# A change to a kernel

A Trainium2 kernel in raw Bass. Each change is traced through the code before it is run; then its result is given, and at the end why.

## The inputs

From the reference program:

~~~python
D_MODEL = 1024
BATCH = 1
SEQ = 256
DEPTH = 2
GRID_W = 64
CTX_LEN = 256
N_BRANCH = 4
BR_W = 512
A_HEADS = 4
A_DQK = 64
A_DV = 2 * A_DQK
A_QBLOCK = 128
ROPE_BASE = 10000.0
HY_W = BR_W
HY_ORDER = 2
HY_SHORT = 3
HY_BANDS = 16
HY_EMB = 1 + 2 * HY_BANDS
HY_HID = 64
HY_MIN_DECAY = math.log(1e-2) / 1.5
HY_MAX_DECAY = math.log(1e-2) / 0.3
FN_W = BR_W
FN_GROUPS = 4
DN_HEADS = 4
DN_DK = 128
DN_DV = 128
DN_SHORT = 3
DN_CHUNK = 64
D_FF = 4 * D_MODEL
EPS = 1e-6
OFF_AQ = 0
OFF_AK = OFF_AQ + A_HEADS * 2 * A_DQK
OFF_AV = OFF_AK + A_HEADS * 2 * A_DQK
OFF_HY = OFF_AV + A_HEADS * A_DV
OFF_FN = OFF_HY + (HY_ORDER + 1) * HY_W
OFF_DN = OFF_FN + FN_W
OFF_DZ = OFF_DN + DN_HEADS * (2 * DN_DK + DN_DV)
OFF_DA = OFF_DZ + DN_HEADS * DN_DV
OFF_DB = OFF_DA + 2 * DN_HEADS
N_IN = OFF_DB + 2 * DN_HEADS
kernel_name = 'hybrid_diffattn_hyena_fnet_gdn_dit'
F32 = jnp.float32
~~~

The reference program's inputs, by name, type and shape:

~~~text
x: float32 [1, 256, 1024]
c: float32 [1, 1024]
ctx: float32 [1, 256, 1024]
c_ctx: float32 [1024]
w_ada: float32 [2, 1024, 6144]
b_ada: float32 [2, 6144]
norm1: float32 [2, 1024]
norm2: float32 [2, 1024]
w_in: float32 [2, 1024, 5648]
attn_qk_gain: float32 [2, 2, 64]
attn_lambda: float32 [2, 4, 64]
attn_subln: float32 [2, 128]
hy_conv: float32 [2, 3, 1536]
hy_w1: float32 [2, 33, 64]
hy_b1: float32 [2, 64]
hy_freq: float32 [2, 2, 64]
hy_w2: float32 [2, 64, 64]
hy_b2: float32 [2, 64]
hy_w3: float32 [2, 64, 2048]
hy_bias: float32 [2, 2, 512]
dn_conv: float32 [2, 3, 1536]
dn_a_log: float32 [2, 2, 4]
dn_dt_bias: float32 [2, 2, 4]
dn_norm: float32 [2, 128]
w_gate: float32 [2, 4, 1024, 1024]
w_branch: float32 [2, 4, 512, 1024]
w_o: float32 [2, 1024, 1024]
w_mlp1: float32 [2, 1024, 4096]
w_mlp2: float32 [2, 4096, 1024]
~~~

## The kernel

This version passes the check below. Parts that the changes do not touch are left out, as marked.

~~~python
import math
from contextlib import ExitStack
import numpy as np
import concourse.bass as bass
from concourse import mybir
F32 = mybir.dt.float32
F32R = mybir.dt.float32r
ALU = mybir.AluOpType
ACT = mybir.ActivationFunctionType
AX = mybir.AxisListType.X
P = 128
D = 1024
KD = D // P
L = 256
T = 2 * L
# ... lines 16 to 20 left out
N_BRANCH = 4
# ... lines 22 to 25 left out
STRIP = 256
KS = 4
RAW = 4
RING = 2
UNITS = 4
WORK = 4
MODS = 48
ATT, HY, FN, DN = range(N_BRANCH)
TABLE = {}
def constant_table():
    parts = []
# ... lines 37 to 96 left out
def build(nc, x, c, ctx, c_ctx, w_ada, b_ada, norm1, norm2, w_in, attn_qk_gain, attn_lambda, attn_subln,
# ... lines 98 to 100 left out
    with es:
# ... lines 102 to 106 left out
        xT = sb("xT", [P, KD, T])
# ... lines 108 to 114 left out
        rstd = sb("rstd", [P, T])
        rows_of[1] = rstd[:, 0:2 * P].rearrange("p (a c) -> p a c", a=2)
        tmp = sb("tmp", [P, 2, T])
# ... lines 118 to 162 left out
        ident, ones = const("ident"), const("ones")
        gates_T = rstd[0:16, :]
        eps, one = const("eps"), const("one")
        psum = es.enter_context(nc.psum_tensor("psum", [P, 8, 512], F32))
        unit_bank = [psum[:, b, :] for b in range(UNITS)]
        work_bank = [psum[:, UNITS + b, :] for b in range(WORK)]
# ... lines 169 to 179 left out
        HN = [carve((KD, T), at=8192), y[:, ATT:HY + 1].rearrange("p n h t -> p (n h) t")]
# ... lines 181 to 196 left out
        t64 = tmp[:].rearrange("p a t -> p (a t)").rearrange("p (g b c) -> p g b c", g=16, b=2)
# ... lines 198 to 235 left out
        vm_banks = []
# ... lines 237 to 241 left out
        O_STAT, QK_STAT, LAM, MAXC, SUMC, HYC = 416, 448, 560, 580, 600, 620
# ... lines 243 to 256 left out
        def its_before(li, e):
            return 8 * li + (e if li < DEPTH - 1 else e - 4)
        def vm_row_chunk(ph, i):
# ... lines 260 to 265 stand in the diff
                return "hn_dve", (0 if n == 0 else 4 + 5 * (n - 1)) + (k // 2 + 1 if n == 0 or k == 0 else
                                                                       2 if k == 1 else k // 2 + 2)
            return "hn_pool", (0 if n == 0 else 4 + 3 * (n - 1)) + (k // 2 + 1 if n == 0 else k // 2)
        def dn_toks(li, blk):
            return toks(li) if blk < 4 else slice(0, T)
# ... lines 271 to 313 left out
        filled = sem("filled")
        work_free = [sem(f"work_free{b}") for b in range(WORK)]
        act_step, dve_step, pool_step = sem("act_step"), sem("dve_step"), sem("pool_step")
# ... lines 317 to 329 stand in the diff
        dnames = "vb_ready kdec_ready r_ready S_ready vn_copied o_added".split()
        SD = {n: [sem(f"{n}{d}") for d in range(2)] for n in dnames}
        counts = {}
# ... lines 333 to 337 left out
        def signals(eng, ins, s):
            k = (str(eng.engine), s.name)
            counts[k] = counts.get(k, 0) + 1
            ins.then_inc(s, 1)
# ... lines 342 to 344 left out
        first_strip, first_unit, first_mark = {}, {}, {}
# ... lines 346 to 369 left out
        def streams(li):
            return range(2) if li < DEPTH - 1 else range(1, 2)
# ... lines 372 to 431 left out
        def add_mods(li, groups, units=1):
# ... lines 433 to 437 left out
        for li in range(DEPTH):
# ... lines 439 to 458 left out
        for at, n in enumerate(load_order):
# ... lines 460 to 476 left out
        fill_at = {}
        @block.tensor
        def _(pe):
            n_fill = [0]
            n_unit = [0]
            n_strip = [0]
            def fill(key):
                n = n_fill[0]
                n_fill[0] += 1
                fill_at[key] = n
                if n >= WORK:
                    pe.wait_ge(work_free[n % WORK], n // WORK)
                return work_bank[n % WORK]
# ... lines 490 to 506 left out
            def mm(o_, a, b, start=True, stop=True):
                return nc.tensor.matmul(o_, a, b, start=start, stop=stop)
            def mm3(o_, a, b, first, last, shared=False):
                for i, (p_, q_) in enumerate(((0, 0), (1, 0), (0, 1))):
                    m = nc.tensor.matmul(o_, a(p_), b(q_), start=first and i == 0, stop=last and i == 2,
                                         skip_group_check=shared)
                return m
# ... lines 514 to 518 left out
            def feature_strips(key, li, act, after=None, between=None, part_ready=None):
                assert first_strip[key, li] == n_strip[0] and first_unit[key, li] == n_unit[0]
                n_blocks = {"dn": 12, "wo": 8}[key]
                for s_ in range(n_blocks // 2):
                    banks = [unit(), unit()]
                    tk = toks(li) if key != "dn" else dn_toks(li, BLK[2 * s_])
                    for kh in range(2):
# ... lines 526 to 531 left out
                        for cb in range(2):
                            m = block_products(banks[cb], w, cb, act(tk), KS * kh, kh, 2, tk)
                            if kh or cb:
                                m.then_inc(unit_done, 1)
                            if kh and after:
                                after(2 * s_ + cb)
                            if between:
# ... lines 539 to 548 stand in the diff
                s_, kh, cb = i // 4, i // 2 % 2, i % 2
                if kh == 0 and cb == 0:
                    fn_banks[:] = [unit(), unit()]
                if cb == 0:
                    fn_w[0] = strip()
                m = block_products(fn_banks[cb], fn_w[0], cb, h_part(toks(li)), KS * kh, kh, 2, toks(li))
# ... lines 555 to 561 stand in the diff
            def token_strip(key, li, j):
                tl = token_tiles(li, key)
                assert tok_strip[key, li, j] == n_strip[0]
# ... lines 565 to 568 left out
                for i, m_ in enumerate(tl):
# ... lines 570 to 602 left out
            def filter_angles(i):
                if i == 0:
                    pe.wait_ge(hyf_loaded, FILTER_SMALL)
                    b = fill(("f1",))
                    mm(b[:, 0:L], f_w1[0:HY_EMB, :], f_feats[0:HY_EMB, :]).then_inc(filled, 1)
                else:
                    pe.wait_ge(S["hyf_sin"], 1)
                    b = fill(("f2",))
                    mm(b[:, 0:L], f_w2, f_s).then_inc(filled, 1)
            def filter_taps(li, n):
                half = slice(HY_HID * li, HY_HID * (li + 1))
                if li + n == 0:
                    pe.wait_ge(S["hyf_sin"], 2)
# ... lines 616 to 621 left out
            def filter_scale(li, n):
                pe.wait_ge(S["hyf_taps"], 2 * li + n + 1)
# ... lines 624 to 668 left out
                        filter_nyquist(0, 0)
                mod_turn(0, FIRST_MODS - 1)
                filter_scale(0, 1)
# ... lines 672 to 685 stand in the diff
                    b = fill(("gates", li))
                    for k in range(KD):
                        m = mm3(b[0:16, :], lambda p_: wab_hl[:, p_, k, :], lambda q_: hhl[:, q_, k, :],
                                k == 0, k == KD - 1)
# ... lines 690 to 697 left out
                def sum_of_squares(p_):
                    pe.wait_ge(S["block_sq"], li * 4 + p_ - 3)
                    b = fill(("ss", li, p_))
                    mm(b[:, dn_toks(li, BLK[p_])], ones, sq_slot(li, p_)).then_inc(filled, 1)
# ... lines 702 to 840 left out
                def turned_products():
                    pe.wait_ge(S["y64_ready"], li + 1)
# ... lines 843 to 851 left out
                def plain_products():
                    b = fill(("V64", li))
                    for st in range(4):
                        for h in range(HEADS):
                            i = HEADS * st + h
                            for d in range(2):
                                _, hi, lo = pairs(d)[d]
                                hs, ls = slice(B * hi, B * hi + B), slice(B * lo, B * lo + B)
                                m = mm(b[hs, B * i:B * i + B], y64[ls, i, :], t_of(d, st, h)[ls, :])
                    m.then_inc(filled, 1)
                def halves(nm, a, r):
                    for half in range(2):
                        b = fill((nm, li, half))
                        for i in range(8):
                            for d in range(2):
                                g = 8 * half + i
                                m = mm(b[64 * d:64 * d + 64, 64 * i:64 * i + 64], a(d, g), r(d, g))
# ... lines 869 to 883 stand in the diff
                    halves("M128", lambda d, g: t64[near[d], g, :, :].rearrange("p b c -> p (b c)"),
                           lambda d, g: y128[near[d], g, :])
                def state_read(st):
                    for nm, a in (("KS", k_of), ("qS", q_of)):
                        for d in range(2):
                            m_ = MT[d][st]
                            if nm == "KS":
                                pe.wait_ge(SD["S_ready"][d], 3 * li + st)
                            if nm == "KS" or reads_out(li, m_):
                                b = fill((nm, li, st, d))
                                heads(b, a(m_), head_of(dS[:, d, :]))
                def new_values(st):
                    for d in range(2):
                        if st:
                            pe.wait_ge(SD["r_ready"][d], 3 * li + st)
                        else:
                            pe.wait_ge(SD["vb_ready"][d], 4 * li + 1)
                            pe.wait_ge(S["u_act" if d else "u_dve"], 2 * li + 2)
# ... lines 902 to 946 left out
            def att(li):
# ... lines 948 to 951 left out
                for i, m_ in enumerate(tiles(li)):
                    pe.wait_ge(S["o_normed"], onum(li, DN, i))
# ... lines 954 to 974 left out
                def scores(u):
                    m_, h = units[u]
                    nk = keys_of(m_)
                    for cc in range(2):
                        b = fill(("s", li, m_, h, cc))
                        sl = slice(64 * cc, 64 * cc + 64)
# ... lines 981 to 1063 left out
            def hyena(li):
# ... lines 1065 to 1069 left out
                ss = list(streams(li))
# ... lines 1071 to 1098 left out
                for i, m_ in enumerate(tiles(li)):
                    pe.wait_ge(S["z_ready"], hyz(li, 1, m_ // 2) + 1)
                    b = fill(("yh", li, m_))
                    turn(b, [HYB["u2"][:, m_, h * P:(h + 1) * P] for h in range(HEADS)]).then_inc(filled, 1)
            def fn_channels(li):
                pe.wait_ge(fnw_loaded, 16 * (li + 1))
                pe.wait_ge(S["fn_u"], 4 * (li + 1))
# ... lines 1106 to 1112 left out
            def fnet(li, gs):
                for s in streams(li):
                    for g in gs:
                        pe.wait_ge(S["fn_v"], fnn(li, s, g) + 1)
# ... lines 1117 to 1128 left out
            def merge(li):
# ... lines 1130 to 1134 left out
                with pe.Fori(0, N_BRANCH) as n:
                    for i in range(12):
# ... lines 1137 to 1147 left out
                        else:
                            if i == 4:
                                pe.wait_ge(S["ysplit"], N_BRANCH * li + 1 + n)
                            for cb in range(2):
                                g = 2 * (j - 4) + cb
                                pe.wait_ge(unit_free[g], (u0 + 8 * jj) // UNITS + 1 + n * 4)
                                block_products(unit_bank[g], w, cb, lambda q_, k: y_hl[:, q_, k, tk], 0, 0, 1, tk)\
                                    .then_inc(unit_done, 1)
# ... lines 1156 to 1162 stand in the diff
                    assert s0 == n_strip[0] and u0 == n_unit[0]
# ... lines 1164 to 1170 stand in the diff
                                pe.wait_ge(unit_free[2 * e + cb], u0 // UNITS + i)
                            for kh in range(2):
                                if li == 0 and e and kh:
# ... lines 1174 to 1211 left out
            def vm_turn(n, i):
                pe.wait_ge(S["vm_copied"], n + 1 + i)
                pe.wait_ge(S["vm_cols"], n + 1 + i)
                nc.tensor.transpose(vm_banks[1][:, 0:P], vm_row, ident).then_inc(S["vm_turned"], 1)
            def leave():
                for i in range(4):
# ... lines 1218 to 1220 left out
                    turn(b, [xT[:, 4 * half + k, m_ * P:(m_ + 1) * P] for k in range(4)]).then_inc(filled, 1)
# ... lines 1222 to 1234 left out
        def filled_bank(eng, key):
            n = fill_at[key]
            eng.wait_ge(filled, n + 1)
            return work_bank[n % WORK]
        def give_fill(eng, key):
            eng.sem_inc(work_free[fill_at[key] % WORK], 1)
# ... lines 1241 to 1257 left out
        def split_lo(eng, n, i=0, step=0):
            r = split_no[n] % RING
            for h in range(2):
                ks = slice(KS // 2 * h, KS // 2 * (h + 1))
                eng.wait_ge(S["hi_ready"], 2 * split_no[n] + h + 1 + i * (2 * step))
                ins = eng.tensor_tensor(whl[:, r, 1, ks], raw_of(n)[:, ks], whl[:, r, 0, ks].bitcast(F32),
# ... lines 1264 to 1266 left out
        def hi_ahead(act, n):
            if split_no[n] + RING < len(split_strips):
                split_hi(act, split_strips[split_no[n] + RING], done=strip_end[n])
        def lo_ahead(eng, n):
            if split_no[n] + RING < len(split_strips):
                split_lo(eng, split_strips[split_no[n] + RING])
# ... lines 1273 to 1290 left out
        def square(eng, cb, li, hf, e, i):
# ... lines 1292 to 1294 left out
            hi, lo = (a_hl[:, o_, bass.ds(i * 4 + g, 1), tk].rearrange("p a t -> p (a t)") for o_ in range(2))
# ... lines 1296 to 1310 left out
        def scale_and_turn(eng, step, li, which, tl, scratch, ready):
            for m_ in tl:
# ... lines 1313 to 1320 left out
                else:
# ... lines 1322 to 1327 left out
                    for dst, a, b in ((q4[0], xa, ca), (q4[1], xb, sb), (q4[2], xb, cb), (q4[3], xa, sa)):
                        ins = eng.tensor_tensor(dst, a, b, ALU.mult)
                    step(ins)
                    eng.tensor_tensor(xa, q4[0], q4[1], ALU.subtract)
                    ins = eng.tensor_tensor(xb, q4[2], q4[3], ALU.add)
# ... lines 1333 to 1441 left out
        def _(act):
            def step(ins, s_=act_step):
                link(act, ins, s_)
            def f(o_, i_, fn, **kw):
                return nc.scalar.activation(o_, i_, fn, **kw)
            def copy(o_, i_):
                return nc.scalar.copy(o_, i_)
            def log_exp_tables():
                nc.scalar.preload_act_table_set("natural_log_exp_and_others")
            def rsqrt(o_, i_, n, s_, done=None, after=None):
                step(f(o_, i_, ACT.Ln, bias=eps[0:o_.shape[0]], scale=1.0 / n))
                if after:
                    after()
                step(f(o_, o_, ACT.Exp, scale=-0.5), s_)
            def load_filter():
# ... lines 1457 to 1463 left out
                act.wait_ge(S["hyf_clear"], 1)
# ... lines 1465 to 1472 left out
            def filter_sine(i):
                act.wait_ge(S["hyf_arg"], i + 1)
                step(f(f_s, f_arg, ACT.Sin), S["hyf_sin"])
            def filter_taps(li, n):
                act.wait_ge(S["hyf_sums"], 2 * li + n + 1)
# ... lines 1478 to 1501 left out
            def mod_row(li, g):
                n = first_strip[("mod", g), li]
                if in_work_bank(li, g):
                    act.wait_ge(filled, fill_at["mg", li, g] + 1)
                else:
                    act.wait_ge(unit_done, strip_end[n + 1])
                if g and in_work_bank(li, g - 1):
                    act.wait_ge(filled, fill_at["mod", li, g - 1] + 1)
                elif g:
                    act.wait_ge(S["mod_turned"], turned_in_unit(li, g - 1))
                if in_work_bank(li, g):
                    step(copy(modrow, work_bank[fill_at["mg", li, g] % WORK][:, 0:STRIP]), S["modrow_ready"])
                    give_fill(act, ("mg", li, g))
                else:
                    u = first_unit[("mod", g), li]
                    step(copy(modrow, unit_bank[u % UNITS][:, 0:STRIP]), S["modrow_ready"])
            def norm(li, which):
                tk = toks(li) if which else slice(0, T)
                n = 2 * li + which
                hn = HN[n > 0]
# ... lines 1522 to 1541 stand in the diff
                    ins.then_inc(S["hhi_ready"], 1)
                if li and which == 0:
                    act.wait_ge(S["vm_turned"], 16)
                    src = vm_banks[1][:, 0:P].rearrange("p (q m) -> p q m", q=4)[:, :, 0]
                    copy(mod[:, 1, 44:48, 1], src).then_inc(S["vm_cols"], 1)
# ... lines 1547 to 1549 left out
            def dn(li):
# ... lines 1551 to 1557 left out
                def root(p_):
                    b = filled_bank(act, ("ss", li, p_))
                    rsqrt(sq_slot(li, p_), b[:, dn_toks(li, BLK[p_])], 1, S["block_rstd"],
                          after=lambda: give_fill(act, ("ss", li, p_)))
# ... lines 1562 to 1612 left out
                def u_diagonal():
                    act.wait_ge(S["u_cleared"], li + 1)
                    act.wait_ge(S["solved"], 2 * li + 1)
                    for q in range(4):
                        qs = slice(B * q, B * q + B)
                        signals(act, f(dnU_g[qs, 16:32, qs], inv_n[qs, 16:32, :], ACT.Identity, scale=-1.0),
                                S["udiag_act"])
                def t_diagonal():
                    act.wait_ge(S["solved"], 2 * li + 2)
                    for d, half in enumerate((slice(0, 64), slice(64, 128))):
# ... lines 1623 to 1629 stand in the diff
                        d, hi, lo = pairs(a)[1]
                        ls = slice(B * lo, B * lo + B)
                        signals(act, f(dnU_g[ls, 16:32, B * hi:B * hi + B], b[ls], ACT.Identity, scale=-1.0),
# ... lines 1633 to 1640 stand in the diff
                    give_fill(act, ("Y128", li, 1))
                def u_128():
                    for half in range(2):
                        b = filled_bank(act, ("M128", li, half)).rearrange("p (g c) -> p g c", g=8)
                        signals(act, f(dnU_g[64:128, 16 + 8 * half:24 + 8 * half, 0:64], b[64:128], ACT.Identity,
                                       scale=-1.0), S["u_act"])
# ... lines 1647 to 1668 left out
                        step(copy(qk_tile(li, 1, u), b), S["token_copied"])
# ... lines 1670 to 1847 left out
            def stat_root(li, i, v, n):
                if i is not None:
                    act.wait_ge(S["stat_ready"], stat_at(li, i))
                rsqrt(v, v, n, S["stat_root"])
            def turned(li, nm, br, gain=None):
                for m_ in tiles(li):
                    b = filled_bank(act, (nm, li, m_))
                    dst = y[:, br, :, m_ * P:(m_ + 1) * P]
# ... lines 1856 to 1862 stand in the diff
                    act.dma_start(xT[:, 0:4, 0:L], hy_table[:, 1024:2048].rearrange("p (k c) -> p k c", k=4))\
                       .then_inc(hyt_loaded, 16)
                else:
                    act.dma_start(hy_tab[:, 0:1024], hy_table[:, 1024:2048]).then_inc(hyt_loaded, 16)
                if li == 0:
                    token_units("ak", li, a_qk[:, 1], ACT.Copy,
                                half_way=lambda: stat_root(li, "q", sm(QK_STAT, 32), 64))
                    lambda_exps()
                    stat_root(li, "k", sm(QK_STAT + 32, 32), 64)
# ... lines 1872 to 1892 left out
                def filters_loaded():
                    act.wait_ge(spectra_kept, 16 * DEPTH)
                    act.wait_ge(filled, fill_at["qkT", li, 1, HEADS - 1] + 1)
# ... lines 1896 to 1911 left out
                def o_scaled(m_):
                    b = filled_bank(act, ("o", li, m_))
                    act.wait_ge(S["inverse_ready"], (0 if li == 0 else NT - 2) + m_ + 1)
                    for h in range(HEADS):
                        ins = f(a_o[:, m_, h * P:(h + 1) * P], b[:, h * P:(h + 1) * P], ACT.Identity,
                                scale=exp_inverse(m_, h))
# ... lines 1918 to 1924 left out
                for u, (m_, h) in enumerate(units):
# ... lines 1926 to 1931 left out
                    for cc in range(2):
                        act.wait_ge(S["max_ready"], 2 * n + cc + 1)
                        b = filled_bank(act, ("s", li, m_, h, cc))
                        par = 2 * (n % 2) + cc
                        step(f(a_P[:, h % 2, cc, 0:nk * P], b[:, 0:nk * P], ACT.Exp, scale=q_scale(m_, h, cc),
                               bias=small[:, MAXC + 8 + par:MAXC + 9 + par],
# ... lines 1938 to 1964 left out
            def fn_copy(li, g):
                tk = toks(li)
                b = unit_bank_of(act, "fn", li, g)
                if g == 0:
                    act.wait_ge(S["zf_ready"], 2 * (hyz(li, 0, 1) + 1))
                step(copy(fn_u_[:, g, tk], b[:, tk]), S["fn_u"])
                give_unit(act, "fn", li, g)
            def hyena(li):
                act.dma_start(HYB["K1"].rearrange("p a b -> p (a b)"), spectra[li, :, 5 * BR_W:10 * BR_W])\
                   .then_inc(hyw1_loaded, 16)
                n0 = first_strip["fn", li]
                ss = list(streams(li))
# ... lines 1977 to 1991 left out
                act.wait_ge(filled, fill_at["ya", li, NT - 1] + 1)
# ... lines 1993 to 2017 left out
                turned(li, "yh", HY)
            def fnet(li, gs):
# ... lines 2020 to 2026 stand in the diff
                enter(act, ph(li, 1))
                s0, u0, m0 = strip_loop("merge", li)
                ends = [strip_end[s0 + i] - m0 for i in range(12)]
                nc.scalar.preload_act_table(ACT.Sigmoid)
                def acc_his(blocks):
                    for i in blocks:
                        act.wait_ge(S["acc_added"], 34 * li + 2 + 8 * (N_BRANCH - 1) + i + 1)
                        copy(acc_hl[:, 0, i, tk], m_acc[:, i, tk]).then_inc(S["acc_hi"], 1)
# ... lines 2035 to 2055 left out
            def vm_copy(n, i):
                act.wait_ge(S["vm_summed"], n + 2 + i)
                copy(vm_row, vm_banks[0][:, 0:P]).then_inc(S["vm_copied"], 1)
            def vm_columns(ph, i):
# ... lines 2060 to 2062 left out
                copy(mod[:, 1, bass.ds(i * 4 + 4 * c0, 4), s_], src).then_inc(S["vm_cols"], 1)
            def mlp(li):
                tk = toks(li)
                for hf in range(2):
                    s0, u0, m0 = strip_loop(("mlp1", hf), li)
                    r0 = 16 * (2 * li + hf)
                    with act.Fori(0, 4) as i:
                        for e in range(2):
# ... lines 2071 to 2074 left out
                            for cb in range(2):
                                g = 2 * e + cb
                                act.wait_ge(mlp_ready[cb], r0 // 2 + e + 1 + i * 2)
                                f(tmp[:, cb, tk], unit_bank[g][:, tk], ACT.Relu).then_inc(S["relu_ready"], 1)
# ... lines 2079 to 2099 left out
            def wo(li):
# ... lines 2101 to 2125 left out
        def _(dve):
            V = nc.vector
            def step(ins, s_=dve_step):
                link(dve, ins, s_)
# ... lines 2130 to 2220 left out
            def mod_cols(li, g):
# ... lines 2222 to 2226 left out
                parts = b[:, 0:STRIP].rearrange("p (f k s) -> p f s k", f=2, k=4)[:, :, 0:2, :]
# ... lines 2228 to 2234 left out
            def amps(li, w):
                ss = slice(1, 2) if li and w else slice(0, 2)
# ... lines 2237 to 2242 left out
            def vm_sums(ph, i, step_, j):
                s_, _ = vm_row_chunk(ph, 0)
                dve.wait_ge(vm_loaded[j], 64 * ph + 16 + i * (16 * step_))
                for k2 in range(2):
# ... lines 2247 to 2250 left out
                    else:
# ... lines 2252 to 2254 left out
                        ins = V.scalar_tensor_tensor(vm_acc if k == 7 else vm_part, w, c_, vm_part, MUL, ADD)
                    ins.then_inc(S["vm_step"], 1)
            def norm(li, which):
# ... lines 2258 to 2265 stand in the diff
                        dve.wait_ge(S[nm], count)
                        dve.wait_ge(S["hhi_ready"], KD * nn + k + 1)
                        for s_ in ss:
                            sl = slice(s_ * L, (s_ + 1) * L)
                            ins = V.scalar_tensor_tensor(hhl[:, 1, k, sl], hn[:, k, sl],
# ... lines 2271 to 2276 stand in the diff
                        ins = V.tensor_tensor(hn[:, k, tk], hn[:, k, tk], rstd[:, tk], MUL)
                    for s_ in ss if nn == 0 else ():
                        sl = slice(s_ * L, (s_ + 1) * L)
# ... lines 2280 to 2292 stand in the diff
                low(2, 3)
                scaled(6)
                low(4, 5, 6, 7)
                dve.wait_ge(S["h_ready"], KD * (nn + 1))
                if nn == 0:
# ... lines 2298 to 2330 left out
            def dn(li):
# ... lines 2332 to 2378 left out
                def key_matrix(m_):
                    b = filled_bank(dve, ("kk", li, m_))
                    for d in range(2):
# ... lines 2382 to 2384 left out
                        for h in range(HEADS):
                            hs = slice(h * P, (h + 1) * P)
                            ins = V.scalar_tensor_tensor(dnA[:, u, hs], b[:, hs], col(BR2, m_, d, h), dnI[:, u, hs],
# ... lines 2388 to 2416 left out
                def y_64():
                    b = filled_bank(dve, ("Y64", li)).rearrange("p (g c) -> p g c", g=16)
                    cp(y64, b, S["y64_ready"])
                    give_fill(dve, ("Y64", li))
                def u_64():
                    b = filled_bank(dve, ("M64", li)).rearrange("p (g c) -> p g c", g=16)
                    for a in range(2):
# ... lines 2424 to 2436 stand in the diff
                    cp(y128[:, 0:8, :], b, S["y128_dve"])
                    give_fill(dve, ("Y128", li, 0))
                def u_128():
                    for half in range(2):
                        b = filled_bank(dve, ("M128", li, half)).rearrange("p (g c) -> p g c", g=8)
                        ts(dnU_g[0:64, 8 * half:8 * half + 8, 64:128], b[0:64], -1.0, None, MUL, s_=S["u_dve"])
                        dve.wait_ge(S["u_act"], 2 * li + half + 1)
# ... lines 2444 to 2452 left out
                def residues(st):
                    for d in range(2):
# ... lines 2455 to 2457 left out
                        for h in range(HEADS):
                            hs = slice(h * P, (h + 1) * P)
                            v = dP1[:, d, hs]
                            ins = V.scalar_tensor_tensor(v, b[:, hs], col(BEG, m_, d, h), v, MUL, ADD)
                        step(ins, SD["r_ready"][d])
                        give_fill(dve, ("KS", li, st, d))
                def read_states(st):
                    for d in range(2):
# ... lines 2466 to 2469 left out
                        if st % 2:
                            for h in range(HEADS):
                                hs = slice(h * P, (h + 1) * P)
                                v = o_dn[:, m_, hs]
                                ins = V.scalar_tensor_tensor(v, b[:, hs], col(EGC, m_, d, h), v, MUL, ADD)
# ... lines 2475 to 2478 left out
                def states(st):
                    for d in range(2):
# ... lines 2481 to 2484 left out
                        else:
                            for h in range(HEADS):
                                hs = slice(h * P, (h + 1) * P)
                                v = dS[:, d, hs]
                                ins = V.scalar_tensor_tensor(v, v, col(ETOT, m_, d, h), b[:, hs], MUL, ADD)
# ... lines 2490 to 2731 left out
            def hyena(li):
                dve.wait_ge(S["hy_u"], 12 * (li + 1))
                ss = streams(li)
# ... lines 2735 to 2756 left out
            def merge(li):
# ... lines 2758 to 2761 left out
                def acc_los(blocks):
                    for k in blocks:
                        dve.wait_ge(S["acc_hi"], KD * li + k + 1)
# ... lines 2765 to 2791 left out
            def residual(key, li, gate):
                n0, per = first_strip[key, li], (2 if key == "wo" else 4)
                for blk in range(KD):
# ... lines 2795 to 2800 left out
                    if key == "wo":
# ... lines 2802 to 2805 left out
                    for s_ in streams(li):
                        sl = slice(s_ * L, (s_ + 1) * L)
                        ins = V.scalar_tensor_tensor(xT[:, blk, sl], b[:, sl], mod[:, li, gate + blk, s_:s_ + 1],
# ... lines 2809 to 2815 stand in the diff
                    s0, u0, m0 = strip_loop(("mlp1", hf), li)
                    r0 = 16 * (2 * li + hf)
                    if hf:
                        dve.wait_ge(unit_done, strip_end[first_strip[("mlp2", 0), li] + 15])
# ... lines 2820 to 2848 left out
        def _(pool):
            G = nc.gpsimd
            def step(ins, s_=pool_step):
                link(pool, ins, s_)
            def norm(li, which):
                n = 2 * li + which
                hn = HN[n > 0]
# ... lines 2856 to 2862 left out
                def scaled(k, done):
                    for s_ in (range(2) if which == 0 else streams(li)):
                        sl = slice(s_ * L, (s_ + 1) * L)
                        ins = G.tensor_scalar(hn[:, k, sl], xT[:, k, sl], amp[:, li, which, k, s_:s_ + 1], None,
                                              ALU.mult)
                    signals(pool, ins, done)
                if n:
# ... lines 2870 to 2875 left out
                    pool.wait_ge(S["xa_ready"], KD * n)
                else:
# ... lines 2878 to 2881 left out
                    pool.wait_ge(S["x_ready"], KD)
# ... lines 2883 to 2885 left out
                pool.wait_ge(S["rstd_ready"], n + 1)
                if n:
                    nm, count = hn_ready(n, 1)
                    pool.wait_ge(S[nm], count)
                if n:
                    pool.wait_ge(S["h_ready"], KD * n + 1)
                for k in range(3 if n else 1, KD, 2):
                    G.tensor_tensor(hn[:, k, tk], hn[:, k, tk], rstd[:, tk], ALU.mult).then_inc(S["hn_pool"], 1)
                pool.wait_ge(S["h_ready"], KD * (n + 1))
# ... lines 2895 to 2903 left out
            def ahead(key, li):
                n0 = first_strip[key, li]
# ... lines 2906 to 2965 left out
            def turn_tables():
                for which in range(2):
                    gain = qkgain[:, 64 * which:64 * which + 64].rearrange("p (a h f) -> p a h f", a=2, h=2)
                    for i in range(4):
                        half = gain[:, :, i % 3 > 0, :].unsqueeze(1).to_broadcast([P, 2, 2, 16])
                        ins = G.tensor_tensor(turns[:, which, i], ropes[i % 2], half, ALU.mult)
                step(ins, S["turns_ready"])
            def add_bias(n):
                for i in (0, 1, 4):
                    ins = G.tensor_tensor(spectrum(n, i), spectrum(n, i), HYB["bias"][:, n, :], ALU.add)
# ... lines 2976 to 3060 left out
~~~

## The check

Each version is built for the chip and then run in the instruction-level simulator with its race detector on. The run must end, and the outputs must be finite and agree with the reference within bounds. A version can fail by a data race, a semaphore race, a deadlock, NaN or inf, wrong values, a read of memory that it has not written, or a refusal by the build. The simulator fills memory that was never written with NaN and refuses most reads of bytes that still belong to an earlier tile.

## Change 1, to the kernel above

~~~diff
--- before.py
+++ after.py
@@ -260,6 +260,12 @@
             return (0, i) if ph == 0 else (1, 4 * (ph - 1) + i)
         def pairs(a):
             return [(0, 2 * a + 1, 2 * a), (1, 2 * a, 2 * a + 1)]
+        def squares_of(n):
+            return 2 * (n - 1)
+        def norm_parts(li, which):
+            return [slice(s_ * L, (s_ + 1) * L) for s_ in (range(2) if which == 0 else streams(li))]
+        def last_of_norm(n):
+            return first_strip["wo", n // 2] + 7 if n % 2 else first_strip[("mlp2", 1), n // 2 - 1] + 15
         def hn_ready(n, k):
             on_dve = k % 2 == 0 or (n and k == 1)
             if on_dve:
@@ -317,13 +323,13 @@
         act_left, dve_left, pool_left = sem("act_left"), sem("dve_left"), sem("pool_left")
         names = ("cols_ready cT_ready rstd_ready h_ready x_ready x_added gate_cols "
                  "g_ready decays_ready block_conv block_silu block_sq block_rstd block_normed block_tok "
-                 "token_copied o_normed y_turned stat_ready stat_root q_ready k_ready qkT_ready max_ready "
-                 "exp_ready a_ready aT_ready turns_ready odd_ready eo_ready anti_ready hyk_ready hyf_clear hyf_arg hyf_sin hyf_cut hyf_sums hyf_taps z_ready zf_ready hy_u fn_u fn_v "
+                 "token_copied o_normed stat_ready stat_root q_ready k_ready qkT_ready max_ready "
+                 "exp_ready a_ready aT_ready norm_part sq_last turns_ready odd_ready eo_ready anti_ready hyk_ready hyf_clear hyf_arg hyf_sin hyf_cut hyf_sums hyf_taps z_ready zf_ready hy_u fn_u fn_v "
                  "sg_ready mul_done acc_added relu_ready out_ready out_ready_dve out_stored hi_ready lo_ready modrow_ready "
                  "hn_dve hn_pool hhi_ready hyf_done yhi_ready ysplit acc_split wab_split sq_summed last_sq acc_hi xa_ready "
                  "gates_turned fn_odd mod_turned amp_ready inverse_ready "
                  "vm_step vm_summed vm_copied vm_turned vm_cols g_split k_sums kr_ready scales_ready far_ready decay_ready A_ready dit_ready it_ready diag_copied solved u_cleared udiag_dve "
-                 "udiag_act tdiag y64_ready m64_dve m64_act t64_dve t64_act y128_dve y128_act u_dve u_act").split()
+                 "udiag_act y64_ready m64_dve m64_act t64_dve y128_dve y128_act u_dve u_act").split()
         S = {n: sem(n) for n in names}
         mlp_ready = [sem(f"mlp_ready{i}") for i in range(2)]
         square_step = [sem(f"square_step{i}") for i in range(2)]
@@ -539,10 +545,15 @@
                                 between(4 * s_ + 2 * kh + cb)
             def both_blocks(banks, w, act, kh, tk, part_ready):
                 for k in range(KS):
-                    part_ready(KS * kh + k)
+                    part_ready(KS * kh + k, 0)
                     for cb in range(2):
-                        m = mm3(banks[cb][:, tk], lambda p_: w[:, p_, k, cb * P:(cb + 1) * P],
-                                lambda q_: act(tk)(q_, KS * kh + k), kh + k == 0, kh == 1 and k == KS - 1)
+                        for p_ in range(2):
+                            mm(banks[cb][:, tk], w[:, p_, k, cb * P:(cb + 1) * P], act(tk)(0, KS * kh + k),
+                               kh + k + p_ == 0, False)
+                    part_ready(KS * kh + k, 1)
+                    for cb in range(2):
+                        m = mm(banks[cb][:, tk], w[:, 0, k, cb * P:(cb + 1) * P], act(tk)(1, KS * kh + k),
+                               False, kh == 1 and k == KS - 1)
                         if k == KS - 1 and (kh or cb):
                             m.then_inc(unit_done, 1)
             def fn_piece(li, i):
@@ -555,7 +566,7 @@
                 if kh or cb:
                     m.then_inc(unit_done, 1)
             def h_part_ready(li, which):
-                return lambda k: pe.wait_ge(S["h_ready"], KD * (2 * li + which) + k + 1)
+                return lambda k, lo: pe.wait_ge(S["h_ready" if lo else "hhi_ready"], KD * (2 * li + which) + k + 1)
             def h_part(tk):
                 return lambda q_, k: hhl[:, q_, k, tk]
             token_banks = []
@@ -672,14 +683,23 @@
             def norm(li, which):
                 tk = toks(li) if which else slice(0, T)
                 n = 2 * li + which
-                b = fill(("ms", li, which))
+                b = fill(("ms", li, which, 0))
                 pe.wait_ge(S["sq_summed"], n + 1)
-                mm(b[:, tk], ones, tmp[:, 1, tk], True, False)
-                if n:
-                    pe.wait_ge(S["last_sq"], 2 * n)
-                    mm(b[:, tk], ones, rstd[:, tk], False, False)
-                pe.wait_ge(S["last_sq"], 2 * n + 1)
-                mm(b[:, tk], ones, tmp[:, 0, tk], False, True).then_inc(filled, 1)
+                at = squares_of(n)
+                if n == 0:
+                    mm(b, ones, tmp[:, 1, :], True, False)
+                    pe.wait_ge(S["last_sq"], 1)
+                    mm(b, ones, tmp[:, 0, :], False, True).then_inc(filled, 1)
+                    return
+                pe.wait_ge(S["last_sq"], n + 1)
+                parts = norm_parts(li, which)
+                banks = [b] + [fill(("ms", li, which, i)) for i in range(1, len(parts))]
+                for b, sl in zip(banks, parts):
+                    for i, v in enumerate((tmp[:, 1, sl], rstd[:, sl])):
+                        mm(b[:, sl], ones, v, i == 0, False)
+                for i, (b, sl) in enumerate(zip(banks, parts)):
+                    pe.wait_ge(S["sq_last"], at + 1 + i)
+                    mm(b[:, sl], ones, tmp[:, 0, sl], False, True).then_inc(filled, 1)
             def dn(li):
                 def gates():
                     pe.wait_ge(S["wab_split"], li + 1)
@@ -869,15 +889,15 @@
                         m.then_inc(filled, 1)
                 def y_halves():
                     pe.wait_ge(S["udiag_dve"], 4 * li + 4)
-                    pe.wait_ge(S["udiag_act"], 4 * li + 4)
+                    pe.wait_ge(S["udiag_act"], 8 * li + 4)
                     pe.wait_ge(S["m64_dve"], 2 * li + 2)
-                    pe.wait_ge(S["m64_act"], 2 * li + 2)
+                    pe.wait_ge(S["m64_act"], 3 * li + 2)
                     far, near = (slice(64, 128), slice(0, 64)), (slice(0, 64), slice(64, 128))
                     halves("Y128", lambda d, g: dnA_g[far[d], 16 * d + g, near[d]],
                            lambda d, g: dnU_g[far[d], 16 * d + g, far[d]])
                 def turned_halves():
                     pe.wait_ge(S["t64_dve"], li + 1)
-                    pe.wait_ge(S["t64_act"], li + 1)
+                    pe.wait_ge(S["m64_act"], 3 * li + 3)
                     pe.wait_ge(S["y128_dve"], li + 1)
                     pe.wait_ge(S["y128_act"], li + 1)
                     near = (slice(0, 64), slice(64, 128))
@@ -1156,7 +1176,7 @@
             def tail(li):
                 tk = toks(li)
                 feature_strips("wo", li, lambda tk: lambda q_, k: acc_hl[:, q_, k, tk],
-                               part_ready=lambda k: pe.wait_ge(S["acc_split"], KD * li + k + 1))
+                               part_ready=lambda k, lo: pe.wait_ge(S["acc_split" if lo else "acc_hi"], KD * li + k + 1))
                 norm(li, 1)
                 for hf in range(2):
                     s0, u0, m0 = strip_loop(("mlp1", hf), li)
@@ -1164,7 +1184,7 @@
                     n_strip[0] += 16
                     n_unit[0] += 16
                     if li == 0 and hf == 0:
-                        vm_banks[:] = [work_bank[(n_fill[0] + a) % WORK] for a in (1, 2)]
+                        vm_banks[:] = [work_bank[(n_fill[0] + a) % WORK] for a in (2, 3)]
                     with pe.Fori(0, 4) as i:
                         for e in range(2):
                             for cb in range(2):
@@ -1522,20 +1542,36 @@
                 if n:
                     act.wait_ge(S["x_added"], 24 * li + 8 * which - 1)
                     f(rstd[:, tk], xT[:, KD - 2, tk], ACT.Square).then_inc(S["last_sq"], 1)
+                else:
+                    act.wait_ge(S["sq_summed"], n + 1)
                     act.wait_ge(S["x_added"], 24 * li + 8 * which)
-                act.wait_ge(S["sq_summed"], n + 1)
-                f(tmp[:, 0, tk], xT[:, KD - 1, tk], ACT.Square).then_inc(S["last_sq"], 1)
+                    f(tmp[:, 0, tk], xT[:, KD - 1, tk], ACT.Square).then_inc(S["last_sq"], 1)
                 if which:
-                    hi_ahead(act, first_strip["wo", li] + 7)
+                    hi_ahead(act, last_of_norm(n))
                 elif li:
                     s0, u0, m0 = strip_loop(("mlp2", 1), li - 1)
                     split_hi(act, s0 + 3 + RING, 3, 4, m0 + 8 + 3 * 8)
-                b = filled_bank(act, ("ms", li, which))
-                rsqrt(rstd[:, tk], b[:, tk], D, S["rstd_ready"], after=lambda: give_fill(act, ("ms", li, which)))
+                if n == 0:
+                    b = filled_bank(act, ("ms", li, which, 0))
+                    rsqrt(rstd[:, tk], b[:, tk], D, S["rstd_ready"], after=lambda: give_fill(act, ("ms", li, which, 0)))
+                ss = range(2) if which == 0 else streams(li)
+                parts = norm_parts(li, which)
+                if n:
+                    for i, sl in enumerate(parts):
+                        b = filled_bank(act, ("ms", li, which, i))
+                        ins = f(rstd[:, sl], b[:, sl], ACT.Ln, bias=eps, scale=1.0 / D)
+                    step(ins)
+                    for i, sl in enumerate(parts):
+                        give_fill(act, ("ms", li, which, i))
+                        f(rstd[:, sl], rstd[:, sl], ACT.Exp, scale=-0.5)\
+                            .then_inc(S["norm_part" if i < len(parts) - 1 else "rstd_ready"], 1)
                 for k in range(KD):
                     nm, count = hn_ready(n, k)
-                    act.wait_ge(S[nm], count)
-                    for s_ in (range(2) if which == 0 else streams(li)):
+                    for s_ in ss:
+                        if n and k + s_ == 0 and len(ss) == 2:
+                            act.wait_ge(S["norm_part"], 2 * n)
+                        else:
+                            act.wait_ge(S[nm], count)
                         sl = slice(s_ * L, (s_ + 1) * L)
                         ins = f(hhl[:, 0, k, sl], hn[:, k, sl], ACT.Identity,
                                 bias=mod[:, li, 24 * which + k, s_:s_ + 1])
@@ -1623,7 +1659,7 @@
                         inv = (inv_n, inv_t)[d][half, 16 * d:16 * d + 16, :]
                         for b_ in range(2):
                             signals(act, f(t64[half, :, b_, :], inv, ACT.Identity, scale=nhalf[half, b_:b_ + 1]),
-                                    S["tdiag"])
+                                    S["udiag_act"])
                 def u_64():
                     b = filled_bank(act, ("M64", li)).rearrange("p (g c) -> p g c", g=16)
                     for a in range(2):
@@ -1633,8 +1669,8 @@
                                 S["m64_act"])
                 def t_64():
                     b = filled_bank(act, ("V64", li)).rearrange("p (g c) -> p g c", g=16)
-                    act.wait_ge(S["tdiag"], 4 * li + 4)
-                    signals(act, f(t64[64:96, :, 1, :], b[64:96], ACT.Identity, scale=-1.0), S["t64_act"])
+                    act.wait_ge(S["udiag_act"], 8 * li + 8)
+                    signals(act, f(t64[64:96, :, 1, :], b[64:96], ACT.Identity, scale=-1.0), S["m64_act"])
                 def y_128():
                     b = filled_bank(act, ("Y128", li, 1)).rearrange("p (g c) -> p g c", g=8)
                     step(copy(y128[:, 8:16, :], b), S["y128_act"])
@@ -1856,7 +1892,7 @@
                     if br == HY and m_ % 2:
                         dst = dst[:, :, ::-1]
                     step(f(dst, hd(b), ACT.Identity, scale=gain) if gain is not None else copy(dst, hd(b)),
-                         S["y_turned"])
+                         act_step)
                     give_fill(act, (nm, li, m_))
             def att(li):
                 if li:
@@ -2020,7 +2056,7 @@
                 for s_ in streams(li):
                     for g in gs:
                         b = filled_bank(act, ("fy", li, s_, g))
-                        step(copy(y[:, FN, g, s_ * L:(s_ + 1) * L], b[:, 0:L]), S["y_turned"])
+                        step(copy(y[:, FN, g, s_ * L:(s_ + 1) * L], b[:, 0:L]), act_step)
                         give_fill(act, ("fy", li, s_, g))
             def merge(li):
                 tk = toks(li)
@@ -2258,8 +2294,9 @@
                 nn = 2 * li + which
                 hn = HN[nn > 0]
                 tk = toks(li) if which else slice(0, T)
-                dve.wait_ge(S["rstd_ready"], nn + 1)
                 ss = range(2) if which == 0 else streams(li)
+                if nn == 0:
+                    dve.wait_ge(S["rstd_ready"], 1)
                 def low(*ks):
                     for k in ks:
                         nm, count = hn_ready(nn, k)
@@ -2271,6 +2308,20 @@
                                                          mod[:, li, 24 * which + k, s_:s_ + 1],
                                                          hhl[:, 0, k, sl].bitcast(F32), ADD, SUB)
                         signals(dve, ins, S["h_ready"])
+                def first_scaled():
+                    dve.wait_ge(S["sq_summed"], nn + 1)
+                    parts = norm_parts(li, which)
+                    for sl in parts:
+                        x = xT[:, KD - 1, sl]
+                        V.tensor_tensor(tmp[:, 0, sl], x, x, MUL).then_inc(S["sq_last"], 1)
+                    for i, sl in enumerate(parts):
+                        if i < len(parts) - 1:
+                            dve.wait_ge(S["norm_part"], 2 * nn - 1)
+                        else:
+                            dve.wait_ge(S["rstd_ready"], nn + 1)
+                        dve.wait_ge(S["xa_ready"], KD * (nn - 1) + 1)
+                        ins = V.tensor_tensor(hn[:, 0, sl], hn[:, 0, sl], rstd[:, sl], MUL)
+                        ins.then_inc(S["norm_part"] if i < len(parts) - 1 else S["hn_dve"], 1)
                 def scaled(k):
                     if nn:
                         dve.wait_ge(S["xa_ready"], KD * (nn - 1) + k + 1)
@@ -2280,13 +2331,15 @@
                         ins = V.scalar_tensor_tensor(hn[:, k, sl], xT[:, k, sl],
                                                      amp[:, li, which, k, s_:s_ + 1], rstd[:, sl], MUL, MUL)
                     ins.then_inc(S["hn_dve"], 1)
-                scaled(0)
                 if nn:
+                    first_scaled()
                     scaled(1)
                     low(0)
                     scaled(2)
                     low(1)
+                    lo_ahead(dve, last_of_norm(nn))
                 else:
+                    scaled(0)
                     scaled(2)
                     low(0, 1)
                 scaled(4)
@@ -2424,13 +2477,13 @@
                         d, hi, lo = pairs(a)[0]
                         ls = slice(B * lo, B * lo + B)
                         step(V.tensor_scalar(dnU_g[ls, 0:16, B * hi:B * hi + B], b[ls], -1.0, None, MUL), S["m64_dve"])
-                    dve.wait_ge(S["m64_act"], 2 * li + 2)
+                    dve.wait_ge(S["m64_act"], 3 * li + 2)
                     give_fill(dve, ("M64", li))
                 def t_64():
                     b = filled_bank(dve, ("V64", li)).rearrange("p (g c) -> p g c", g=16)
-                    dve.wait_ge(S["tdiag"], 4 * li + 4)
+                    dve.wait_ge(S["udiag_act"], 8 * li + 8)
                     ts(t64[32:64, :, 0, :], b[32:64], -1.0, None, MUL, s_=S["t64_dve"])
-                    dve.wait_ge(S["t64_act"], li + 1)
+                    dve.wait_ge(S["m64_act"], 3 * li + 3)
                     give_fill(dve, ("V64", li))
                 def y_128():
                     b = filled_bank(dve, ("Y128", li, 0)).rearrange("p (g c) -> p g c", g=8)
@@ -2809,7 +2862,8 @@
                                                      xT[:, blk, sl], MUL, ADD)
                     step(ins, S["x_added"])
                     dve.sem_inc(unit_free[(first_unit[key, li] + blk) % UNITS], 1)
-                lo_ahead(dve, n0 + 4 * per - 1)
+                if key == ("mlp2", 0):
+                    lo_ahead(dve, n0 + 4 * per - 1)
             def mlp(li):
                 tk = toks(li)
                 for hf in range(2):
~~~

### Trace

1. The hunks, in order.
- New helpers `squares_of`, `norm_parts`, `last_of_norm`.
- Semaphores: `norm_part` and `sq_last` added; `y_turned`, `tdiag`, `t64_act` dropped.
- `both_blocks`: hi products first, then lo; `part_ready` gains a flag. `h_part_ready` waits on `hhi_ready` or `h_ready`.
- PE `norm`: for n>0 one work bank per part; waits on `sq_summed`, `last_sq`, `sq_last`.
- `y_halves`, `turned_halves`: new counts on `udiag_act`, `m64_act`.
- `tail`: waits on `acc_hi` or `acc_split`. `vm_banks` offsets become (2, 3).
- ACT `norm`: for n>0 the square of block KD-1 leaves ACT; Ln and Exp run per part; `norm_part`.
- ACT `t_diagonal`, `t_64` signal on merged semaphores. `turned` and `fnet` step on `act_step`.
- DVE `norm`: `first_scaled` writes `tmp[:, 0]` and `hn[:, 0]`; `lo_ahead` moves in.
- DVE `u_64`, `t_64` counts; `residual` keeps its last `lo_ahead`, the one behind the loop, only for ("mlp2", 0).

2. Norm counts. n=0 is (0,0); n=1 is (0,1), two parts; n=2 is (1,0), two parts; n=3 is (1,1), `streams(1)` gives one part, columns 256:512.
`last_sq`: ACT adds one per norm, so it reads 1, 2, 3, 4. PE waits 1 for n=0, then `n + 1` = 2, 3, 4. These match.
`sq_last`: DVE adds 2, 2, 1. PE waits `at + 1 + i` with at = 0, 2, 4, giving 1, 2; 3, 4; 5. Each value has a producer.
`rstd_ready`: one per norm, from the last Exp; DVE and Pool wait n+1.

3. Can two engines meet one wait on `norm_part`? For n=1 the Exp of part 0 makes it 1. DVE waits `2 * nn - 1` = 1, then its multiply makes it 2. ACT waits `2 * n` = 2 at k=0, s_=0. For n=2 the values are 3 and 4, and ACT's increment to 3 is issued after its own wait for 2. For n=3 `len(parts) - 1` is 0, so nothing touches it. The increments alternate through waits, and each wait has one source.
`hn_dve` still gets one increment for k=0, on the last part. ACT at k=0, s_=1 waits `hn_ready(n, 0)` = 4+5(n-1)+1, which is that increment.

4. `tmp[:, 0, sl]` written by DVE. Who read it before? The removed ACT write waited `sq_summed` n+1, and `first_scaled` opens with `dve.wait_ge(S["sq_summed"], nn + 1)`. The other removed wait was `x_added` for block KD-1. Its writer is DVE `residual`, ending in `step(ins, S["x_added"])`, which calls `link(dve, ins, s_)`. The Trainium skill, "VectorE: DVE Perf Modes", warns that a same-engine read after write needs a semaphore. The body of `link` is left out. Its printed use, as in `rsqrt` where `step` stands between Ln and the Exp that reads it, is as a wait on the own instruction. Both operands are SBUF fp32 starting at partition 0, which is legal for `tensor_tensor`.

5. `rstd` overwritten by Ln. PE reads `rstd[:, sl]` (the square of block KD-2) in the first loop, for both parts, before either closing matmul. Ln of part 0 waits `filled_bank`, raised by the closing matmul of part 0. The Trainium skill, "PSUM — Partial Sum Buffer", states that matmuls start and complete in program order, so both reads of `rstd` have ended. The Square's write precedes through `last_sq`. `step(ins)` sits on the second Ln only; the same page gives ScalarE's queue as strict FIFO, and the first Ln writes disjoint columns ahead of it. Both `give_fill` calls follow that step.

6. PSUM groups in `norm`. Each part has its own bank with `start` on i == 0 and `stop` on the `tmp[:, 0]` product, so no start clears another group's bits. ACT reads bank 0 while PE writes bank 1, a different bank. `filled` rises once per fill in fill order. The second `fill` waits `work_free` of a bank from three fills before the first "ms" fill, whose readers belong to an earlier phase. `sq_last` depends on `sq_summed` and DVE program order, not on these fills, so no cycle is formed here.

7. `vm_banks`. Let f be the fill number at norm(0,1). Before: f was "ms", `n_fill` = f+1, the banks were f+2 and f+3 mod 4, and norm(1,0) took f+1. Now norm(0,1) takes f and f+1, `n_fill` = f+2, and offsets (2, 3) give f+4 and f+5, that is f and f+1 mod 4. Norm(1,0) takes f+2 and f+3, clear of the vm banks, which offsets (1, 2) would not have been. The next fill f+4 lands on `vm_banks[0]`, and f+5 on `vm_banks[1]`, as the next two fills did before. The vm banks are now those that Ln of norm(0,1) read. Is the first vm write ordered after it? The write sits inside the `mlp1` loop under `li == 0 and e and kh`, after the e=0 products that consume `hhl`, which descends from `rstd_ready` and hence from both Ln. The waits in that loop are left out.

8. `both_blocks`. Per bank and k the products are (w0,hi), (w1,hi), (w0,lo), the same three as `mm3`. `start` holds only at kh+k+p_ == 0, once per bank; `stop` at kh == 1, k == 3 on the lo product. `unit_done` increments keep their condition and order, three per strip pair. `hhi_ready` rises KD times per norm, and DVE's `low` already uses `KD * nn + k + 1`, equal to the new PE count. `acc_hi` is waited at `KD * li + k + 1` in `acc_los`, the same count as in `tail`.

9. Merged semaphores. `udiag_act`: `u_diagonal` adds 4 and `t_diagonal` adds 2×2 = 4, so 8 per layer. The wait `8 * li + 4` means u done provided u is issued first; u waits `solved` 2li+1 and t waits 2li+2, which agrees. The wait `8 * li + 8` covers both, giving 8 and 16. `m64_act`: `u_64` adds 2, `t_64` adds 1. Waits 3li+2 and 3li+3 need `u_64` first. The call order is left out; definitions on both ACT and DVE put `u_64` first. All increments come from ACT alone.

10. Dropped `y_turned`. The diff removes no wait on it, so it served only the step itself; `act_step` does that. No use of the dropped names remains in the printed lines.

11. Moved `lo_ahead`. `last_of_norm(1)` = wo+7, equal to n0+4·2-1; `last_of_norm(2)` = ("mlp2",1) of layer 0 +15, equal to n0+4·4-1. The call for ("mlp2",1) of layer 1 is dropped; `lo_ahead` is guarded by `split_no[n] + RING < len(split_strips)`, and ACT prints no matching `split_hi` after the last norm. Does the later position block? PE's first strip after the norm was split one ring turn earlier; the second is this one. Before it DVE runs `first_scaled`, `scaled(1)`, `low(0)`, `scaled(2)`, `low(1)`, needing `hhi_ready` and `xa_ready`, neither behind that strip's lo split. ACT's `split_hi` precedes its Ln, so `hi_ready` arrives first.

12. Weighing. No fault certain on every schedule was found; counts agree for n = 0 to 3 and both layers. The riskiest new access is DVE's read of `xT[:, KD - 1, sl]`, closed by `step(ins, S["x_added"])`; next is the Exp of part 0, ordered through the step on the second Ln, then the reuse of the norm's banks as `vm_banks`. A race report at one of these remains possible, but the version is forecast to pass.

Verdict before the run: it passes the check (chance of passing: 70 in 100).

### Result

The version passed the check. It also gave the right result on a Trainium2 chip.

## Why change 1 passed

A near version failed with a data race:

~~~text
PsumBankConflict: PSUM bank conflict (core 0): Activation READ(psum) and the earlier PE WRITE(psum) both use PSUM bank 5, partitions 0-31, and nothing orders them: the earlier instruction is PE instruction #3649 and engine Activation is only synchronized with PE instructions through #3648.
Prior Instruction I-3604 :  PE Matmult wait:S[sq_last]>=2 out=[dt.float32@psum_set+2816:[[4096, 128], [1, 256]]] in=[dt.float32@tmp_set+256:[[1024, 128], [1, 256]], dt.float32@tab_set+128:[[900, 128], [1, 128]]] start_tensor_calc=False stop_tensor_calc=True tile_size=(128, 128) tile_position=(0, 0)  update:S[filled]++1
[cut]
~~~

From that version to this one (the hunks that bear on the fault; 3 others are left out):

~~~diff
--- before.py
+++ after.py
@@ -682,5 +684,5 @@
                 tk = toks(li) if which else slice(0, T)
                 n = 2 * li + which
-                b = fill(("ms", li, which))
+                b = fill(("ms", li, which, 0))
                 pe.wait_ge(S["sq_summed"], n + 1)
                 at = squares_of(n)
@@ -691,12 +693,12 @@
                     return
                 pe.wait_ge(S["last_sq"], n + 1)
-                parts = [slice(s_ * L, (s_ + 1) * L) for s_ in (range(2) if which == 0 else streams(li))]
-                for sl in parts:
+                parts = norm_parts(li, which)
+                banks = [b] + [fill(("ms", li, which, i)) for i in range(1, len(parts))]
+                for b, sl in zip(banks, parts):
                     for i, v in enumerate((tmp[:, 1, sl], rstd[:, sl])):
-                        nc.tensor.matmul(b[:, sl], ones, v, start=i == 0, stop=False, skip_group_check=True)
-                for i, sl in enumerate(parts):
+                        mm(b[:, sl], ones, v, i == 0, False)
+                for i, (b, sl) in enumerate(zip(banks, parts)):
                     pe.wait_ge(S["sq_last"], at + 1 + i)
-                    m = nc.tensor.matmul(b[:, sl], ones, tmp[:, 0, sl], start=False, stop=True, skip_group_check=True)
-                    m.then_inc(S["norm_part"] if i < len(parts) - 1 else filled, 1)
+                    mm(b[:, sl], ones, tmp[:, 0, sl], False, True).then_inc(filled, 1)
             def dn(li):
                 def gates():
@@ -1183,5 +1185,5 @@
                     n_unit[0] += 16
                     if li == 0 and hf == 0:
-                        vm_banks[:] = [work_bank[(n_fill[0] + a) % WORK] for a in (1, 2)]
+                        vm_banks[:] = [work_bank[(n_fill[0] + a) % WORK] for a in (2, 3)]
                     with pe.Fori(0, 4) as i:
                         for e in range(2):
@@ -1551,25 +1553,22 @@
                     split_hi(act, s0 + 3 + RING, 3, 4, m0 + 8 + 3 * 8)
                 if n == 0:
-                    b = filled_bank(act, ("ms", li, which))
-                    rsqrt(rstd[:, tk], b[:, tk], D, S["rstd_ready"], after=lambda: give_fill(act, ("ms", li, which)))
+                    b = filled_bank(act, ("ms", li, which, 0))
+                    rsqrt(rstd[:, tk], b[:, tk], D, S["rstd_ready"], after=lambda: give_fill(act, ("ms", li, which, 0)))
                 ss = range(2) if which == 0 else streams(li)
-                parts = [slice(s_ * L, (s_ + 1) * L) for s_ in ss]
+                parts = norm_parts(li, which)
                 if n:
                     for i, sl in enumerate(parts):
-                        if i < len(parts) - 1:
-                            act.wait_ge(S["norm_part"], 3 * n - 2)
-                            b = work_bank[fill_at["ms", li, which] % WORK]
-                        else:
-                            b = filled_bank(act, ("ms", li, which))
+                        b = filled_bank(act, ("ms", li, which, i))
                         ins = f(rstd[:, sl], b[:, sl], ACT.Ln, bias=eps, scale=1.0 / D)
                     step(ins)
-                    give_fill(act, ("ms", li, which))
                     for i, sl in enumerate(parts):
-                        f(rstd[:, sl], rstd[:, sl], ACT.Exp, scale=-0.5)                            .then_inc(S["norm_part" if i < len(parts) - 1 else "rstd_ready"], 1)
+                        give_fill(act, ("ms", li, which, i))
+                        f(rstd[:, sl], rstd[:, sl], ACT.Exp, scale=-0.5)\
+                            .then_inc(S["norm_part" if i < len(parts) - 1 else "rstd_ready"], 1)
                 for k in range(KD):
                     nm, count = hn_ready(n, k)
                     for s_ in ss:
                         if n and k + s_ == 0 and len(ss) == 2:
-                            act.wait_ge(S["norm_part"], 3 * n)
+                            act.wait_ge(S["norm_part"], 2 * n)
                         else:
                             act.wait_ge(S[nm], count)
~~~

The riskiest place was the new split of `norm` into two column parts, where ACT starts the Ln of part 0 while PE still has to close part 1. The line `banks = [b] + [fill(("ms", li, which, i)) for i in range(1, len(parts))]` gives each part its own bank, each closing matmul raises `filled`, and ACT reads only through `filled_bank(act, ("ms", li, which, i))`.

The near version kept both parts in one bank. ACT waited only for `norm_part` at `3 * n - 2`, raised by the closing matmul of part 0. The message names I-3604, which waits `sq_last>=2`, writes 256 columns and raises `filled`: the closing matmul of part 1 at n=1, since `at + 1 + i` is 2. ACT was synchronized through #3648 and this matmul is #3649, so the ACT read, which the message cuts off, is the Ln of part 0 in bank 5: it is the one printed read of that bank that waits only for the closing matmul of part 0.

The rule comes from the Trainium skill, "PSUM — Partial Sum Buffer", and the message agrees: two engines on one bank and 32-partition quadrant collide even on disjoint columns, with wrong data possible. No chip run of the near version is shown. The extra fill explains offsets (2, 3): the vm banks become those of norm (0,1), and norm (1,0) takes the other two.

The trace in hindsight. Step 6 decided it: one bank per part, with ACT reading one while PE writes the other, is what the near version lacked. Step 7 added the bank count that keeps norm (1,0) off `vm_banks`. Steps 4, 7 and 9 rested on left-out lines: the body of `link`, the waits in the `mlp1` loop, and the call order of `u_64` and `t_64`; step 11 inferred the ring position of the strips. Step 12 ranked the `xT[:, KD - 1, sl]` read first and left the question of one bank per part out of its ranking. The pass settles its three race doubts for the simulator's check.

To carry over. When a PSUM result is split into column parts so that ScalarE or VectorE can start on one part early, check that each part has its own bank, or quadrant, and its own completion wait, since disjoint columns do not separate engines. Then recount every bank index derived from the fill counter.
